# A change to a kernel

A Trainium2 kernel in Tile for eight cores. Each change is traced through the code before it is run; then its result is given, and at the end why.

## The inputs

From the reference program:

~~~python
D_MODEL = 1024
BATCH = 1
SEQ = 1024
DEPTH = 1
HEAD_DIM = 64
ATTN_Q_HEADS = D_MODEL // (2 * HEAD_DIM)
ATTN_KV_HEADS = ATTN_Q_HEADS // 4
ATTN_GROUP = ATTN_Q_HEADS // ATTN_KV_HEADS
ATTN_WIDTH = ATTN_Q_HEADS * HEAD_DIM
KV_WIDTH = ATTN_KV_HEADS * HEAD_DIM
WINDOW = 128
BLOCK = 128
ROPE_THETA = 500000.0
ROT_DIM = HEAD_DIM // 4
RWKV_HEADS = D_MODEL // (2 * HEAD_DIM)
RWKV_WIDTH = RWKV_HEADS * HEAD_DIM
DECAY_RANK = 64
ICLR_RANK = 64
GATE_RANK = 128
N_BRANCH = 2
D_FF = 4 * D_MODEL
PLE_DIM = 256
NORM_EPS = 1e-6
GN_EPS = 64e-5
O_Q = 0
O_K = O_Q + ATTN_WIDTH
O_V = O_K + KV_WIDTH
O_RWKV = O_V + KV_WIDTH
RWKV_COLS = 3 * RWKV_WIDTH + DECAY_RANK + ICLR_RANK + GATE_RANK
O_GATE = O_RWKV + RWKV_COLS
IN_COLS = O_GATE + N_BRANCH * D_MODEL
kernel_name = 'hybrid_swa_rwkv7_encoder'
~~~

The reference program's inputs, by name, type and shape, before any split over the cores:

~~~text
x: bfloat16 [1, 1024, 1024]
p: bfloat16 [1, 1, 1024, 256]
norm_mix: bfloat16 [1, 1024]
w_in: bfloat16 [1, 1024, 4608]
shift_mu: bfloat16 [1, 1792]
q_norm: bfloat16 [1, 64]
k_norm: bfloat16 [1, 64]
sink: bfloat16 [1, 8]
w0: bfloat16 [1, 2, 512]
w2: bfloat16 [1, 2, 64, 512]
a0: bfloat16 [1, 2, 512]
a2: bfloat16 [1, 2, 64, 512]
g2: bfloat16 [1, 128, 512]
k_k: bfloat16 [1, 512]
k_a: bfloat16 [1, 512]
r_k: bfloat16 [1, 2, 8, 64]
lnx_w: bfloat16 [1, 512]
lnx_b: bfloat16 [1, 512]
w_up_attn: bfloat16 [1, 512, 1024]
w_up_rwkv: bfloat16 [1, 512, 1024]
w_out: bfloat16 [1, 1024, 1024]
norm_ffn: bfloat16 [1, 1024]
w_ff1: bfloat16 [1, 1024, 4096]
w_ff2: bfloat16 [1, 4096, 1024]
norm_ple: bfloat16 [1, 1024]
w_ple_gate: bfloat16 [1, 1024, 1024]
w_ple: bfloat16 [1, 256, 1024]
~~~

## The kernel

This version passes the check below. Parts that the changes do not touch are left out, as marked.

~~~python
import math
import contextlib
import numpy as np
import ml_dtypes
import concourse.bass as bass
from concourse import mybir
BF = mybir.dt.bfloat16
F32 = mybir.dt.float32
I32 = mybir.dt.int32
OP = mybir.AluOpType
AF = mybir.ActivationFunctionType
AX = mybir.AxisListType
ALL = ("core_a", "core_b", "hbm")
GROUPS = [list(range(8))]
NB = ml_dtypes.bfloat16
def input_shard_spec():
    return {
        "p": (None, None, ALL, None),
        "w0": (None, None, ALL),
        "w2": (None, None, None, ALL),
        "a0": (None, None, ALL),
        "a2": (None, None, None, ALL),
# ... lines 23 to 28 left out
def _tables():
    ident = np.eye(128, dtype=np.float32)
# ... lines 31 to 37 left out
    NT = np.where(same & lt, -1.0, 0.0)
    N = NT.T
# ... lines 40 to 42 left out
    masku = np.concatenate([NT, NT, N, Mr, Mr], 1)
# ... lines 44 to 65 left out
def kernel(tc, ins, outs):
# ... lines 67 to 69 left out
    V, A, G, T, S = nc.vector, nc.scalar, nc.gpsimd, nc.tensor, nc.sync
    consts_np, am_np, rope_np = _tables()
    consts_d = nc.inline_tensor(consts_np, name="consts_t")
    am_d = nc.inline_tensor(am_np, name="am_t")
    rope_d = nc.inline_tensor(rope_np, name="rope_t")
    pid = nc.partition_id()
    def mm(o, l, r, start=True, stop=True):
        return T.matmul(o, lhsT=l, rhs=r, start=start, stop=stop)
    cp_state = [0]
    def evac(o, i):
        cp_state[0] += 1
        if cp_state[0] % 2:
            A.activation(o, i, AF.Copy)
        else:
            V.tensor_copy(o, i)
    with tc.sbuf_pool(name="cst", bufs=1) as cst, \
# ... lines 86 to 91 left out
         contextlib.ExitStack() as es:
        def rpool(nm):
            return tc.sbuf_pool(name=nm, bufs=1, side="right", reuse_waits="tile")
        def lpool(nm):
            return tc.sbuf_pool(name=nm, bufs=1, side="left", reuse_waits="tile")
        def rsqrt_small(src, n, nm):
            y = act.tile([128, n], F32, name=nm + "_y")
            t = act.tile([128, n], F32, name=nm + "_t")
            V.tensor_scalar(y[:].bitcast(I32), src.bitcast(I32), -0.5, 1597463007.0, OP.mult, OP.add)
            for _ in range(2):
                V.tensor_tensor(t[:], y[:], y[:], OP.mult)
                V.scalar_tensor_tensor(t[:], t[:], -0.5, src, OP.mult, OP.mult)
                V.scalar_tensor_tensor(y[:], t[:], 1.5, y[:], OP.add, OP.mult)
            return y
        with rpool("p1") as p1:
            pE_g = lpool("pE")
            pE = pE_g.__enter__()
            pz_g = rpool("pz")
            pz = pz_g.__enter__()
            def zoff(t_):
                V.memset(t_[0:64, :, 64:128], 0.0)
                V.memset(t_[64:128, :, 0:64], 0.0)
            hT = pE.tile([128, 8, 1280], BF, name="hT")
            V.memset(hT[:, :, 0:128], 0.0)
            V.memset(hT[:, :, 1152:1280], 0.0)
            Abd = p1.tile([128, 16, 128], BF, name="Abd")
            Bbd = p1.tile([128, 16, 128], BF, name="Bbd")
            Kbd = p1.tile([128, 16, 128], BF, name="Kbd")
            GTs = p1.tile([128, 16, 128], BF, name="GTs")
            W1g = [p1.tile([128, 4, 128], BF, name="W1g%d" % i) for i in range(2)]
            for t_ in (Abd, Bbd, Kbd, GTs, W1g[0], W1g[1]):
                zoff(t_)
            zero = cst.tile([128, 128], BF, name="zero")
            V.memset(zero[:], 0.0)
            ones = cst.tile([128, 128], BF, name="ones")
            V.memset(ones[:], 1.0)
            xts = []
            for b in range(8):
                xt_ = pE.tile([128, 1024], BF, name="xt", tag="xt", bufs=8)
                S.dma_start(out=xt_[:], in_=ins["x"][0, b * 128:(b + 1) * 128, :])
                xts.append(xt_)
            cc = cst.tile([128, 128 + 64 + 512 + 512], BF, name="cc")
            A.dma_start(out=cc[:], in_=consts_d[:, :])
            ident = cc[:, 0:128]
            istack = cc[:, 128:192]
            masku = cc[:, 192:704]
            tri = cc[:, 704:1216].rearrange("p (d c) -> p d c", d=2)
            gmix = cst.tile([128, 8], BF, name="gmix")
            A.dma_start(out=gmix[:], in_=ins["norm_mix"][0, :].rearrange("(kt p) -> p kt", p=128))
            wr = pE.tile([128, 8, 384], BF, name="wr")
            G.memset(wr[:, :, 320:384], 0.0)
            S.dma_start(out=wr[:, :, 128:256], in_=w_in[0, :, 2304:2432].rearrange("(kt p) c -> p kt c", p=128))
            for j, dst in ((0, 0), (1, 64), (2, 256)):
                S.dma_start(out=wr[:, :, dst:dst + 64],
                            in_=w_in[0, :, bass.ds(pid * 64 + 768 + j * 512, 64)].rearrange("(kt p) c -> p kt c", p=128))
            mub = cst.tile([128, 4], BF, name="mub")
            G.memset(mub[:], 0.0)
            smu = ins["shift_mu"]
            w2a = cst.tile([65, 128], BF, name="w2a")
            a2a = cst.tile([128, 128], BF, name="a2a")
            G.memset(a2a[0:64, :], 0.0)
            pc = cst.tile([128, 4], BF, name="pc")
            lnb = cst.tile([128, 2, 64], BF, name="lnb")
            def col(ap):
                return ap.unsqueeze(1)
            G.dma_start(out=mub[:, 1:2], in_=col(smu[0, 1536:1664]))
# ... lines 158 to 171 left out
            def bigA():
                return wp.tile([128, 8, 1024], BF, name="bigA", tag="bigA", bufs=2)
            def ldw(t, src, n=1024, gate=False):
                for kh in range(2):
                    i_ = S.dma_start(out=t[:, kh * 4:kh * 4 + 4, 0:n],
                                     in_=src[kh * 512:kh * 512 + 512].rearrange("(kt p) c -> p kt c", p=128))
                    if gate and kh == 0:
                        tc.add_manual_dep(i_.ins, gate_dma.ins.name,
                                          mybir.DependencyInfo(mybir.DependencyClass.Sync, mybir.DependencyReason.DATA),
                                          reason="small loads first")
                return t
            wqkv = ldw(bigA(), w_in[0, :, 0:768], 768, gate=True)
            rop = cst.tile([128, 3, 16], F32, name="rop")
            G.dma_start(out=rop[:], in_=rope_d[bass.ds(pid * 128, 384), :].rearrange("(b q) c -> q b c", q=128))
            qkn = cst.tile([128, 2, 64], BF, name="qkn")
            G.dma_start(out=qkn[:, 0, :], in_=ins["q_norm"][0:1, :].broadcast_to([128, 64]))
            G.dma_start(out=qkn[:, 1, :], in_=ins["k_norm"][0:1, :].broadcast_to([128, 64]))
            amk = cst.tile([128, 384], BF, name="amk")
            G.dma_start(out=amk[:], in_=am_d[bass.ds(pid, 1), :, :].rearrange("o q k -> q (o k)"))
            snk = cst.tile([128, 8], BF, name="snk")
            G.dma_start(out=snk[:], in_=ins["sink"][0:1, :].broadcast_to([128, 8]))
            xo = act.tile([128, 1024], BF, name="xo")
            G.dma_start(out=xo[:], in_=ins["x"][0, bass.ds(pid * 128, 128), :])
            po = act.tile([128, 256], BF, name="po")
            G.dma_start(out=po[:], in_=ins["p"][0, 0])
            gff = cst.tile([128, 8], BF, name="gff")
            G.dma_start(out=gff[:], in_=ins["norm_ffn"][0, :].rearrange("(kt p) -> p kt", p=128))
            gpl = cst.tile([128, 8], BF, name="gpl")
            G.dma_start(out=gpl[:], in_=ins["norm_ple"][0, :].rearrange("(kt p) -> p kt", p=128))
            wgl = wp.tile([128, 8, 128], BF, name="wgl")
            S.dma_start(out=wgl[:], in_=w_in[0, :, 2432:2560].rearrange("(kt p) c -> p kt c", p=128))
            wg = [ldw(bigA(), w_in[0, :, 2560:3584])]
            wple = wp.tile([128, 2, 1024], BF, name="wple")
            S.dma_start(out=wple[:], in_=ins["w_ple"][0].rearrange("(kt p) c -> p kt c", p=128))
            g2t = wp.tile([128, 512], BF, name="g2t")
            S.dma_start(out=g2t[:], in_=ins["g2"][0])
            wg.append(ldw(bigA(), w_in[0, :, 3584:4608]))
            gm32 = cst.tile([128, 8], F32, name="gm32")
            V.tensor_copy(gm32[:], gmix[:])
            mh = cst.tile([128, 4], F32, name="mh")
            m1 = cst.tile([128, 4], F32, name="m1")
            pf = cst.tile([128, 4], F32, name="pf")
            def derive_mu(a, b):
                V.tensor_scalar(mh[:, a:b], mub[:, a:b], 0.5, None, OP.mult)
                V.tensor_scalar(m1[:, a:b], mub[:, a:b], -1.0, 1.0, OP.mult, OP.add)
            ssx = act.tile([128, 8], F32, name="ssx")
            for rr in range(2):
                for b in range(rr * 4, rr * 4 + 4):
                    if b % 2 == 0:
                        junk = pE.tile([128, 1024], BF, name="junkA")
                        A.activation(junk[:], xts[b][:], AF.Square, accum_out=ssx[:, b:b + 1])
                    else:
                        junk2 = pE.tile([128, 1024], BF, name="junkV")
                        V.tensor_tensor_reduce(junk2[:], xts[b][:], xts[b][:], 1.0, 0.0, OP.mult, OP.add, ssx[:, b:b + 1])
                sx = act.tile([128, 4], F32, name="sx%d" % rr)
# ... lines 227 to 234 left out
                for k2 in range(4):
                    pt = psb.tile([128, 2, 512], BF, name="pt", tag="b")
# ... lines 237 to 241 left out
                    for kk in range(2):
                        kt = k2 * 2 + kk
                        dst = hT[:, kt, 128 + rr * 512:128 + rr * 512 + 512]
                        if kk == 0:
                            A.activation(dst, pt[:, kk, :], AF.Copy, scale=gm32[:, kt:kt + 1])
                        else:
                            V.tensor_scalar(dst, pt[:, kk, :], gm32[:, kt:kt + 1], None, OP.mult)
            zp = []
            for g in range(3):
                z = pz.tile([128, 1026], BF, name="z%d" % g)
                V.memset(z[:, 0:1], 0.0)
                V.memset(z[:, 1025:1026], 0.0)
                zp.append(z)
            for g in (1, 0, 2):
                for rr in range(2):
                    pzz = psz.tile([128, 512], F32, name="pzz", tag="z")
                    for kt in range(8):
                        mm(pzz[:], wr[:, kt, g * 128:(g + 1) * 128], hT[:, kt, 128 + rr * 512:128 + rr * 512 + 512],
                           kt == 0, kt == 7)
                    evac(zp[g][:, 1 + rr * 512:1 + rr * 512 + 512], pzz[:])
            ho = act.tile([128, 8, 384], BF, name="ho")
            V.tensor_copy(ho[:], hT[:, :, bass.ds(pid * 128, 384)])
            pE_g.__exit__(None, None, None)
            pZ_g = lpool("pZ")
            pZ = pZ_g.__enter__()
            def tmp(nm):
                return pZ.tile([128, 1024], BF, name=nm, tag="tmp", bufs=3)
            def shift(g):
                z = zp[g]
                s_ = tmp("zs%d" % g)
                V.tensor_tensor(s_[:], z[:, 0:1024], z[:, 2:1026], OP.add)
                t_ = tmp("zt%d" % g)
                V.tensor_scalar(t_[:], z[:, 1:1025], m1[:, g:g + 1], None, OP.mult)
                m_ = (p1 if g == 2 else pZ).tile([128, 1024], BF, name="zm%d" % g)
                V.scalar_tensor_tensor(m_[:], s_[:], mh[:, g:g + 1], t_[:], OP.mult, OP.add)
                return m_
            derive_mu(1, 2)
            zwa = shift(1)
            thw = pZ.tile([65, 1024], BF, name="thw")
            G.memset(thw[64:65, :], 1.0)
            A.activation(thw[0:64, :], zwa[0:64, :], AF.Tanh)
            lwt = pZ.tile([128, 8, 128], BF, name="lwt")
            for hb in range(2):
                pw = psb.tile([128, 4, 128], F32, name="pw", tag="b")
                for b in range(4):
                    mm(pw[:, b, :], thw[:, (hb * 4 + b) * 128:(hb * 4 + b + 1) * 128], w2a[:])
                lwf = pZ.tile([128, 4, 128], F32, name="lwf", tag="lwf", bufs=2)
# ... lines 289 to 292 left out
            V.tensor_scalar(pf[:, 1:2], pc[:, 2:3], 0.5, None, OP.mult)
            V.tensor_scalar(pf[:, 2:3], pc[:, 2:3], -0.5, 1.0, OP.mult, OP.add)
            V.tensor_copy(pf[:, 3:4], pc[:, 1:2])
            ath = pZ.tile([128, 1024], BF, name="ath")
            for hb in range(2):
                pa = psb.tile([128, 512], F32, name="pa", tag="b")
                mm(pa[:], a2a[:], zwa[:, hb * 512:(hb + 1) * 512])
                A.activation(ath[:, hb * 512:(hb + 1) * 512], pa[:], AF.Tanh, bias=pf[:, 0:1], scale=0.5)
            derive_mu(0, 1)
            zrk = shift(0)
            Ep = pZ.tile([128, 1024], BF, name="Ep")
            Ex = pZ.tile([128, 1024], BF, name="Ex")
            Em = pZ.tile([128, 1024], BF, name="Em")
            PCc = act.tile([128, 16], F32, name="PCc")
            PCs = act.tile([128, 16], F32, name="PCs")
            nPC = act.tile([128, 16], F32, name="nPC")
            for b2 in range(4):
                pl = psb.tile([128, 2, 2, 128], F32, name="pl", tag="b")
# ... lines 311 to 328 left out
            rd = pZ.tile([128, 1024], BF, name="rd")
            kd = pZ.tile([128, 1024], BF, name="kd")
            V.tensor_copy(kd[0:64, :], zrk[64:128, :])
            V.tensor_copy(kd[64:128, :], zrk[64:128, :])
            kk0 = tmp("kk0")
            V.tensor_scalar(kk0[:], kd[:], pf[:, 3:4], None, OP.mult)
            sq = tmp("sq")
            V.tensor_tensor(sq[:], kk0[:], kk0[:], OP.mult)
            pn = psb.tile([128, 8], F32, name="pn", tag="b")
            for b in range(8):
                mm(pn[:, b:b + 1], sq[:, b * 128:(b + 1) * 128], ones[:, 0:1])
            nsq = act.tile([128, 8], F32, name="nsq")
            V.tensor_scalar(nsq[:], pn[:], 0.5, 1e-24, OP.mult, OP.max)
            nrm = rsqrt_small(nsq[:], 8, "nrm")
            V.tensor_copy(rd[0:64, :], zrk[0:64, :])
            V.tensor_copy(rd[64:128, :], zrk[0:64, :])
            dg = pZ.tile([128, 8, 128], BF, name="dg")
            for b in range(8):
                V.tensor_scalar(dg[:, b, :], ident, nrm[:, b:b + 1], None, OP.mult)
            kkn = pZ.tile([128, 1024], BF, name="kkn")
            for hb in range(2):
                pb = psb.tile([128, 512], F32, name="pb", tag="b")
                mm(pb[:], ones[:], dg[:, hb * 4:hb * 4 + 4, :].rearrange("p a b -> p (a b)"))
                V.tensor_tensor(kkn[:, hb * 512:(hb + 1) * 512], pb[:], kk0[:, hb * 512:(hb + 1) * 512], OP.mult)
            kf = tmp("kf")
            V.tensor_scalar(kf[:], ath[:], pf[:, 1:2], pf[:, 2:3], OP.mult, OP.add)
            kdir = pZ.tile([128, 1024], BF, name="kdir")
            V.tensor_tensor(kdir[:], kd[:], kf[:], OP.mult)
            aa = tmp("aa")
            V.tensor_scalar(aa[:], ath[:], 0.5, 0.5, OP.mult, OP.add)
            bb_ = pZ.tile([128, 1024], BF, name="bb_")
            V.tensor_tensor(bb_[:], kkn[:], aa[:], OP.mult)
            Rst = p1.tile([128, 1024], BF, name="Rst")
            def c3(t, d):
                return t[d * 64:d * 64 + 64, :].rearrange("p (c t) -> p c t", c=16)
            for d in range(2):
                sl = slice(d * 64, d * 64 + 64)
                V.tensor_tensor(Abd[sl, :, sl], c3(kkn, d), c3(Ex, d), OP.mult)
                V.tensor_tensor(Bbd[sl, :, sl], c3(bb_, d), c3(Em, d), OP.mult)
                V.tensor_tensor(Kbd[sl, :, sl], c3(kdir, d), c3(Em, d), OP.mult)
            V.tensor_tensor(Rst[:], rd[:], Ep[:], OP.mult)
            derive_mu(2, 3)
            zv = shift(2)
            rk = p1.tile([128, 1024], BF, name="rk")
            G.tensor_tensor(rk[:], rd[:], kdir[:], OP.mult)
            zvd = pZ.tile([128, 16, 2, 64], BF, name="zvd")
            for dd in range(2):
                V.tensor_copy(zvd[:, :, dd, :], zv[:].rearrange("p (c t) -> p c t", c=16))
            vt = p1.tile([128, 16, 64], BF, name="vt")
            for hb in range(2):
                pv8 = psb.tile([128, 8, 64], F32, name="pv8", tag="b")
                for i in range(8):
                    mm(pv8[:, i, :], zvd[:, hb * 8 + i].rearrange("p a b -> p (a b)"), ident[:, 0:64])
                evac(vt[:, hb * 8:hb * 8 + 8, :], pv8[:])
            pZ_g.__exit__(None, None, None)
            wpB_g = lpool("wpB")
            wpB = wpB_g.__enter__()
            es.push(wpB_g)
            def bigB():
                return wpB.tile([128, 8, 1024], BF, name="bigB", tag="bigB", bufs=3)
# ... lines 389 to 400 left out
            RpT = p1.tile([128, 16, 64], BF, name="RpT")
            HPs = p1.tile([128, 16, 64], F32, name="HPs")
            U0 = p1.tile([128, 16, 64], BF, name="U0")
            mr = p1.tile([128, 16, 128], BF, name="mr")
            Xn = p1.tile([128, 16, 64], BF, name="Xn")
            G.memset(Xn[0:64, 0, :], 0.0)
            G.memset(Xn[64:128, 15, :], 0.0)
            px8 = psx.tile([128, 8, 64], F32, name="px8", tag="x")
            cur_s = [None, None]
            def chain(s):
                if s == 0:
                    cb = p1.tile([128, 64], BF, name="cb", tag="cb", bufs=3)
                    G.tensor_copy(cb[:], HPs[:, 0, :])
                    cf = HPs[:, 0, :]
                else:
                    pb_, pf_ = cur_s
                    px = px8[:, s % 8, :]
                    mm(px, GTs[:, s, :], pb_)
                    u_ = p1.tile([128, 64], F32, name="cu", tag="cu", bufs=2)
                    V.scalar_tensor_tensor(u_[:], pf_, PCs[:, s:s + 1], HPs[:, s, :], OP.mult, OP.add)
                    cb = p1.tile([128, 64], BF, name="cb", tag="cb", bufs=3)
                    V.scalar_tensor_tensor(cb[:], px, nPC[:, s:s + 1], u_[:], OP.mult, OP.add)
                    cf_ = p1.tile([128, 64], F32, name="cf", tag="cf", bufs=2)
                    V.scalar_tensor_tensor(cf_[:], px, nPC[:, s:s + 1], u_[:], OP.mult, OP.add)
                    cf = cf_[:]
                cur_s[0], cur_s[1] = cb[:], cf
                G.tensor_copy(Xn[0:64, s + 1, :], cb[0:64])
                G.tensor_copy(Xn[64:128, 14 - s, :], cb[64:128])
            ev = [0]
            def bal(o, i):
                A.activation(o, i, AF.Copy)
            def group(g):
                ch = [2 * g, 2 * g + 1, 14 - 2 * g, 15 - 2 * g]
                W1 = W1g[g % 2]
                ms = pM.tile([128, 4, 384], BF, name="ms", tag="ms", bufs=2)
                for i, c in enumerate(ch):
                    csl = slice(c * 64, c * 64 + 64)
                    pm = psb.tile([128, 512], F32, name="pm", tag="b")
                    mm(pm[:, 0:128], Bbd[:, c, :], Abd[:, c, :])
                    mm(pm[:, 128:256], Kbd[:, c, :], Abd[:, c, :])
                    mm(pm[:, 256:384], Abd[:, c, :], Bbd[:, c, :])
                    mm(pm[:, 384:448], Bbd[:, c, :], Rst[:, csl])
                    mm(pm[:, 448:512], Kbd[:, c, :], Rst[:, csl])
                    V.tensor_tensor(ms[:, i, :], pm[:, 0:384], masku[:, 0:384], OP.mult)
                    V.tensor_tensor(mr[:, c, :], pm[:, 384:512], masku[:, 384:512], OP.mult)
                zb = psz.tile([128, 4, 128], F32, name="zb", tag="z")
                for i, c in enumerate(ch):
                    mm(zb[:, i, 0:64], Abd[:, c, :], istack)
                for i, c in enumerate(ch):
                    mm(zb[:, i, 64:128], ms[:, i, 128:256], vt[:, c, :])
                QT = lambda i: ms[:, i, 0:128]
                Q = lambda i: ms[:, i, 256:384]
                Zc = pM.tile([128, 4, 128], BF, name="Zc", tag="Zc", bufs=4)
                V.tensor_copy(Zc[:], zb[:])
                for lv in range(6):
                    zb = psz.tile([128, 4, 128], F32, name="zb", tag="z")
                    for i in range(4):
                        mm(zb[:, i, :], QT(i), Zc[:, i, :])
                    if lv < 5:
                        Zn = pM.tile([128, 4, 128], BF, name="Zc", tag="Zc", bufs=4)
                        V.tensor_tensor(Zn[:], zb[:], Zc[:], OP.add)
                        Zc = Zn
                    if lv < 4:
                        nxs = []
                        for h in range(2):
                            pq = psb.tile([128, 2, 256], F32, name="pq", tag="b")
# ... lines 467 to 469 left out
                            nx = pM.tile([128, 2, 256], BF, name="nx", tag="nx", bufs=6)
                            bal(nx[:], pq[:])
                            nxs.append(nx)
                        QT = lambda i, nxs=nxs: nxs[i // 2][:, i % 2, 0:128]
                        Q = lambda i, nxs=nxs: nxs[i // 2][:, i % 2, 128:256]
                    elif lv == 4:
                        pq = psb.tile([128, 4, 128], F32, name="pq4", tag="b")
                        for i in range(4):
                            mm(pq[:, i, :], Q(i), QT(i))
                        nx4 = pM.tile([128, 4, 128], BF, name="nx4", tag="nx4", bufs=2)
                        bal(nx4[:], pq[:])
                        QT = lambda i, nx4=nx4: nx4[:, i, :]
                tk = []
                for nm, src in (("tB", Bbd), ("tK", Kbd)):
                    pk = psb.tile([128, 4, 128], F32, name="pk", tag="b")
                    for i, c in enumerate(ch):
                        mm(pk[:, i, :], src[:, c, :], ident)
                    t_ = pM.tile([128, 4, 128], BF, name=nm, tag=nm, bufs=2)
                    bal(t_[:], pk[:])
                    tk.append(t_)
                V.tensor_tensor(W1[0:64, :, 0:64], zb[0:64, :, 0:64], Zc[0:64, :, 0:64], OP.add)
                V.tensor_tensor(W1[64:128, :, 64:128], zb[64:128, :, 0:64], Zc[64:128, :, 0:64], OP.add)
                V.tensor_tensor(U0[:, 4 * g:4 * g + 4, :], zb[:, :, 64:128], Zc[:, :, 64:128], OP.add)
                for h in range(2):
                    pg = psb.tile([128, 2, 256], F32, name="pg", tag="b")
# ... lines 495 to 509 left out
                    V.tensor_tensor(RpT[:, 4 * g + h * 2:4 * g + h * 2 + 2, :],
                                    Rst[:, c * 64:(c + 2) * 64].rearrange("p (a b) -> p a b", a=2),
                                    pg[:, :, 128:192], OP.subtract)
            pos = {}
            for g in range(4):
                for i, c in enumerate([2 * g, 2 * g + 1, 14 - 2 * g, 15 - 2 * g]):
                    pos[c] = 4 * g + i
            for g in range(4):
                group(g)
                chain(2 * g)
                chain(2 * g + 1)
# ... lines 521 to 523 left out
            pbn = psb.tile([128, 8], F32, name="pbn", tag="b")
            for b in range(8):
                mm(pbn[:, b:b + 1], rk[:, b * 128:(b + 1) * 128], pc[:, 3:4])
            bon = act.tile([128, 8], F32, name="bon")
            V.tensor_copy(bon[:], pbn[:])
            pvt = psb.tile([128, 8, 64], F32, name="pvt", tag="b")
            for b in range(8):
                mm(pvt[:, b, :], zv[:, b * 128:(b + 1) * 128], ident[:, 0:64])
            bvf = pY.tile([128, 8, 64], F32, name="bvf")
            V.tensor_tensor(bvf[:], pvt[:], bon[:].unsqueeze(2).broadcast_to([128, 8, 64]), OP.mult)
            bv = pY.tile([128, 8, 64], BF, name="bv")
            V.tensor_tensor(bv[:], bvf[:], lnb[:, 1, :].unsqueeze(1).broadcast_to([128, 8, 64]), OP.add)
            py = psz.tile([128, 8, 64], F32, name="py", tag="z")
            mm(py[:].rearrange("p a b -> p (a b)"), zero[:], masku, True, False)
            def yreg(c):
                return py[(c % 2) * 64:(c % 2) * 64 + 64, c // 2, :]
            for c in list(range(0, 16, 2)) + list(range(1, 16, 2)):
# ... lines 541 to 546 left out
            ysq = pY.tile([128, 8, 64], F32, name="ysq")
            A.activation(ysq[:], py[:], AF.Square)
            st2 = act.tile([128, 2, 8], F32, name="st2")
            V.tensor_reduce(st2[:, 0, :], py[:], AX.X, OP.add)
            V.tensor_reduce(st2[:, 1, :], ysq[:], AX.X, OP.add)
            mean = act.tile([128, 8], F32, name="mean")
            V.tensor_scalar(mean[:], st2[:, 0, :], 1.0 / 64, None, OP.mult)
            msq = act.tile([128, 8], F32, name="msq")
            V.tensor_tensor(msq[:], mean[:], mean[:], OP.mult)
            var = act.tile([128, 8], F32, name="var")
# ... lines 557 to 560 left out
            ysb = pY.tile([128, 8, 64], F32, name="ysb")
            yn = pY.tile([128, 8, 64], BF, name="yn")
            yo = pY.tile([128, 8, 64], BF, name="yo")
# ... lines 564 to 567 left out
            pyt = psb.tile([64, 8, 128], BF, name="pyt", tag="b")
            for b in range(8):
                T.transpose(pyt[:, b, :], yo[:, b, :], ident)
            ysend = pY.tile([64, 8, 128], BF, name="ysend")
            V.tensor_copy(ysend[:], pyt[:])
            ry = act.tile([64, 8, 128], BF, name="ry")
# ... lines 574 to 579 left out
            pq_ = psf.tile([128, 512], F32, name="pq_", tag="f")
            for kt in range(8):
                mm(pq_[:], hq(kt), wqkv[:, kt, 0:512], kt == 0, kt == 7)
            qk = act.tile([128, 14, 64], F32, name="qk")
            A.activation(qk[:, 0:8, :], pq_[:].rearrange("p (h d) -> p h d", h=8), AF.Copy)
            vv = act.tile([128, 3, 128], BF, name="vv")
            for b in range(3):
                pkv = psf.tile([128, 256], F32, name="pkv", tag="f")
                for kt in range(8):
                    mm(pkv[:], ho[:, kt, b * 128:(b + 1) * 128], wqkv[:, kt, 512:768], kt == 0, kt == 7)
                V.tensor_copy(qk[:, 8 + 2 * b:10 + 2 * b, :], pkv[:, 0:128].rearrange("p (h d) -> p h d", h=2))
                A.activation(vv[:, b, :], pkv[:, 128:256], AF.Copy)
            qsq = act.tile([128, 14, 64], F32, name="qsq")
            A.activation(qsq[:], qk[:], AF.Square)
            qss = act.tile([128, 14], F32, name="qss")
            V.tensor_reduce(qss[:], qsq[:], AX.X, OP.add)
            V.tensor_scalar(qss[:], qss[:], 1.0 / 64, 1e-6, OP.mult, OP.add)
            qrs = rsqrt_small(qss[:], 14, "qrs")
            V.tensor_scalar(qrs[:, 0:8], qrs[:, 0:8], 0.125, None, OP.mult)
            V.tensor_tensor(qk[:], qk[:], qrs[:].unsqueeze(2).broadcast_to([128, 14, 64]), OP.mult)
            V.tensor_tensor(qk[:, 0:8, :], qk[:, 0:8, :], qkn[:, 0, :].unsqueeze(1).broadcast_to([128, 8, 64]), OP.mult)
            V.tensor_tensor(qk[:, 8:14, :], qk[:, 8:14, :], qkn[:, 1, :].unsqueeze(1).broadcast_to([128, 6, 64]), OP.mult)
            cosb = act.tile([128, 14, 8], F32, name="cosb")
            sinb = act.tile([128, 14, 8], F32, name="sinb")
# ... lines 604 to 607 left out
            rt = act.tile([128, 4, 14, 8], F32, name="rt")
            V.tensor_tensor(rt[:, 0], qk[:, :, 0:8], cosb[:], OP.mult)
            V.tensor_tensor(rt[:, 1], qk[:, :, 8:16], sinb[:], OP.mult)
            V.tensor_tensor(rt[:, 2], qk[:, :, 8:16], cosb[:], OP.mult)
            V.tensor_tensor(rt[:, 3], qk[:, :, 0:8], sinb[:], OP.mult)
            V.tensor_tensor(qk[:, :, 0:8], rt[:, 0], rt[:, 1], OP.subtract)
            V.tensor_tensor(qk[:, :, 8:16], rt[:, 2], rt[:, 3], OP.add)
            qhl = act.tile([128, 8, 2, 64], BF, name="qhl")
            khl = act.tile([128, 6, 2, 2, 64], BF, name="khl")
# ... lines 617 to 621 left out
            qT = act.tile([128, 8, 128], BF, name="qT")
            kT = act.tile([128, 2, 2, 384], BF, name="kT")
            pqt = psf.tile([128, 8, 128], BF, name="pqt", tag="f")
# ... lines 625 to 627 left out
            for w in range(2):
                pkt = psf.tile([128, 2, 384], BF, name="pkt", tag="f")
                for b in range(3):
                    for g in range(2):
                        T.transpose(pkt[:, g, b * 128:(b + 1) * 128],
                                    khl[:, 2 * b + g, w].rearrange("p a b -> p (a b)"), ident)
                A.activation(kT[:, w], pkt[:], AF.Copy)
            mx = act.tile([128, 8], F32, name="mx")
            ngm = act.tile([128, 8], F32, name="ngm")
            sme = act.tile([128, 8], F32, name="sme")
            oraw = act.tile([128, 8, 64], F32, name="oraw")
            for h in range(8):
                pS = psf.tile([128, 384], F32, name="pS", tag="f")
                mm(pS[:], ident, amk[:], True, False)
                mm(pS[:], qT[:, h, :], kT[:, 1, h // 4, :], False, False)
                mm(pS[:], qT[:, h, :], kT[:, 0, h // 4, :], False, True)
                V.tensor_reduce(mx[:, h:h + 1], pS[:], AX.X, OP.max)
                V.tensor_scalar(ngm[:, h:h + 1], mx[:, h:h + 1], snk[:, h:h + 1], -1.0, OP.max, OP.mult)
                Pb = act.tile([128, 384], BF, name="Pb", tag="Pb", bufs=2)
                A.activation(Pb[:], pS[:], AF.Exp, bias=ngm[:, h:h + 1], accum_out=sme[:, h:h + 1])
                pPT = psf.tile([128, 3, 128], BF, name="pPT", tag="f")
                for b in range(3):
                    T.transpose(pPT[:, b, :], Pb[:, b * 128:(b + 1) * 128], ident)
                PT = act.tile([128, 3, 128], BF, name="PT", tag="PT", bufs=2)
                evac(PT[:], pPT[:])
                pO = psf.tile([128, 64], F32, name="pO", tag="f")
                for b in range(3):
                    mm(pO[:], PT[:, b, :], vv[:, b, (h // 4) * 64:(h // 4) * 64 + 64], b == 0, b == 2)
                evac(oraw[:, h, :], pO[:])
            sk = act.tile([128, 8], F32, name="sk")
            V.tensor_tensor(sk[:], snk[:], ngm[:], OP.add)
# ... lines 659 to 661 left out
            ao = act.tile([128, 512], BF, name="ao")
            V.tensor_tensor(ao[:].rearrange("p (h d) -> p h d", h=8), oraw[:],
                            sk[:].unsqueeze(2).broadcast_to([128, 8, 64]), OP.mult)
            pat = psf.tile([128, 4, 128], BF, name="pat", tag="f")
            for k in range(4):
                T.transpose(pat[:, k, :], ao[:, k * 128:(k + 1) * 128], ident)
            aoT = act.tile([128, 4, 128], BF, name="aoT")
            V.tensor_copy(aoT[:], pat[:])
            gth = act.tile([128, 2048], BF, name="gth")
            for n in range(4):
                pgt = psf.tile([128, 512], F32, name="pgt", tag="f")
# ... lines 673 to 675 left out
            pgl = psf.tile([128, 130], F32, name="pgl", tag="f")
            for kt in range(8):
                mm(pgl[:], wgl[:, kt, :], ho[:, kt, 127:257], kt == 0, kt == 7)
            zg = act.tile([128, 130], F32, name="zg")
            A.activation(zg[:], pgl[:], AF.Copy)
            derive_mu(3, 4)
            zgs = act.tile([128, 128], F32, name="zgs")
            V.tensor_tensor(zgs[:], zg[:, 0:128], zg[:, 2:130], OP.add)
            zgt = act.tile([128, 128], F32, name="zgt")
# ... lines 685 to 687 left out
            sg = act.tile([128, 128], BF, name="sg")
            V.tensor_scalar(sg[:], zgt[:], 0.5, 0.5, OP.mult, OP.add)
            gsb = act.tile([64, 8, 128], BF, name="gsb")
            for hh in range(2):
                pgg = psf.tile([64, 4, 128], F32, name="pgg", tag="f")
# ... lines 693 to 695 left out
            ppt = psf.tile([128, 2, 128], BF, name="ppt", tag="f")
            for k in range(2):
                T.transpose(ppt[:, k, :], po[:, k * 128:(k + 1) * 128], ident)
            pT = act.tile([128, 2, 128], BF, name="pT")
            V.tensor_copy(pT[:], ppt[:])
            pwh = act.tile([128, 1024], BF, name="pwh")
            for n in range(2):
                pp = psf.tile([128, 512], F32, name="pp", tag="f")
# ... lines 704 to 706 left out
            mg0 = act.tile([128, 1024], BF, name="mg0")
            for n in range(2):
                pu = psf.tile([128, 512], F32, name="pu", tag="f")
# ... lines 710 to 712 left out
            rwT = act.tile([128, 4, 128], BF, name="rwT")
# ... lines 714 to 717 left out
        with rpool("p2") as p2:
            mgb = p2.tile([128, 1024], BF, name="mgb")
            mg1 = p2.tile([128, 1024], F32, name="mg1")
            for n in range(2):
                sl = slice(n * 512, n * 512 + 512)
                pu = psb.tile([128, 512], F32, name="pu2", tag="b")
# ... lines 724 to 727 left out
            def transp(src, g, nm):
                dst = p2.tile([128, 8, 128], BF, name=nm)
                p_ = psf.tile([128, 8, 128], BF, name="ptt", tag="f")
                for k in range(8):
                    T.transpose(p_[:, k, :], src[:, k * 128:(k + 1) * 128], ident)
                if g is None:
                    V.tensor_copy(dst[:], p_[:])
                else:
                    V.tensor_tensor(dst[:], p_[:], g[:].unsqueeze(2).broadcast_to([128, 8, 128]), OP.mult)
                return dst
            mT = transp(mgb, None, "mT")
            x1 = p2.tile([128, 1024], F32, name="x1")
            x1b = p2.tile([128, 1024], BF, name="x1b")
            for n in range(2):
                sl = slice(n * 512, n * 512 + 512)
                po2 = psb.tile([128, 512], F32, name="po2", tag="b")
# ... lines 744 to 748 left out
            jk = p2.tile([128, 1024], F32, name="jk")
            s1 = p2.tile([128, 2], F32, name="s1")
            A.activation(jk[:], x1[:], AF.Square, accum_out=s1[:, 0:1])
            V.tensor_scalar(s1[:, 1:2], s1[:, 0:1], 1.0 / 1024, 1e-6, OP.mult, OP.add)
            r2 = p2.tile([128, 1], F32, name="r2")
            V.reciprocal(r2[:], s1[:, 1:2])
            hid = p2.tile([128, 32, 128], BF, name="hid")
            for f4 in range(8):
                pf1 = psb.tile([128, 4, 128], F32, name="pf1", tag="b")
# ... lines 758 to 761 left out
                rl = p2.tile([128, 4, 128], F32, name="rl", tag="rl", bufs=2)
                A.activation(rl[:], pf1[:], AF.Relu)
                V.tensor_tensor(hid[:, f4 * 4:f4 * 4 + 4, :], rl[:], rl[:], OP.mult)
            x2 = p2.tile([128, 1024], F32, name="x2")
            x2b = p2.tile([128, 1024], BF, name="x2b")
            pfs = [psz.tile([128, 512], F32, name="pf2", tag="z") for _ in range(2)]
# ... lines 768 to 775 left out
            s2 = p2.tile([128, 2], F32, name="s2")
# ... lines 777 to 780 left out
            ob = p2.tile([128, 1024], BF, name="ob")
            for n in range(2):
                sl = slice(n * 512, n * 512 + 512)
                pgp = psb.tile([128, 512], F32, name="pgp", tag="b")
                for k in range(8):
                    mm(pgp[:], x2T[:, k, :], wpg[:, k, sl], k == 0, k == 7)
                th = p2.tile([128, 512], F32, name="th", tag="th", bufs=2)
# ... lines 788 to 790 left out
            every = p2.tile([128, 8, 1024], BF, name="every")
# ... lines 792 to 797 left out
~~~

## The check

Each version is built for the chip and then run in the instruction-level simulator with its race detector on. The run must end, and the outputs must be finite and agree with the reference within bounds. A version can fail by a data race, a semaphore race, a deadlock, NaN or inf, wrong values, a read of memory that it has not written, or a refusal by the build. The simulator fills memory that was never written with NaN and refuses most reads of bytes that still belong to an earlier tile. Tile gives a tile its slot at its first write; tiles of one tag take their slots in the order in which the code first writes them, while other ready work may be reordered; a deadlock over slots is found when the kernel is built.

## Change 1, to the kernel above

~~~diff
--- before.py
+++ after.py
@@ -112,15 +112,11 @@
                 V.memset(t_[0:64, :, 64:128], 0.0)
                 V.memset(t_[64:128, :, 0:64], 0.0)
             hT = pE.tile([128, 8, 1280], BF, name="hT")
-            V.memset(hT[:, :, 0:128], 0.0)
-            V.memset(hT[:, :, 1152:1280], 0.0)
             Abd = p1.tile([128, 16, 128], BF, name="Abd")
             Bbd = p1.tile([128, 16, 128], BF, name="Bbd")
             Kbd = p1.tile([128, 16, 128], BF, name="Kbd")
             GTs = p1.tile([128, 16, 128], BF, name="GTs")
             W1g = [p1.tile([128, 4, 128], BF, name="W1g%d" % i) for i in range(2)]
-            for t_ in (Abd, Bbd, Kbd, GTs, W1g[0], W1g[1]):
-                zoff(t_)
             zero = cst.tile([128, 128], BF, name="zero")
             V.memset(zero[:], 0.0)
             ones = cst.tile([128, 128], BF, name="ones")
@@ -131,13 +127,13 @@
                 S.dma_start(out=xt_[:], in_=ins["x"][0, b * 128:(b + 1) * 128, :])
                 xts.append(xt_)
             cc = cst.tile([128, 128 + 64 + 512 + 512], BF, name="cc")
-            A.dma_start(out=cc[:], in_=consts_d[:, :])
+            S.dma_start(out=cc[:], in_=consts_d[:, :])
             ident = cc[:, 0:128]
             istack = cc[:, 128:192]
             masku = cc[:, 192:704]
             tri = cc[:, 704:1216].rearrange("p (d c) -> p d c", d=2)
             gmix = cst.tile([128, 8], BF, name="gmix")
-            A.dma_start(out=gmix[:], in_=ins["norm_mix"][0, :].rearrange("(kt p) -> p kt", p=128))
+            S.dma_start(out=gmix[:], in_=ins["norm_mix"][0, :].rearrange("(kt p) -> p kt", p=128))
             wr = pE.tile([128, 8, 384], BF, name="wr")
             G.memset(wr[:, :, 320:384], 0.0)
             S.dma_start(out=wr[:, :, 128:256], in_=w_in[0, :, 2304:2432].rearrange("(kt p) c -> p kt c", p=128))
@@ -246,19 +242,28 @@
                             A.activation(dst, pt[:, kk, :], AF.Copy, scale=gm32[:, kt:kt + 1])
                         else:
                             V.tensor_scalar(dst, pt[:, kk, :], gm32[:, kt:kt + 1], None, OP.mult)
+            V.memset(hT[:, :, 0:128], 0.0)
+            V.memset(hT[:, :, 1152:1280], 0.0)
             zp = []
             for g in range(3):
                 z = pz.tile([128, 1026], BF, name="z%d" % g)
                 V.memset(z[:, 0:1], 0.0)
                 V.memset(z[:, 1025:1026], 0.0)
                 zp.append(z)
+            derive_mu(1, 2)
+            derive_mu(0, 1)
+            derive_mu(2, 3)
+            zt = [pz.tile([128, 1024], BF, name="zt%d" % g) for g in range(3)]
             for g in (1, 0, 2):
                 for rr in range(2):
                     pzz = psz.tile([128, 512], F32, name="pzz", tag="z")
                     for kt in range(8):
                         mm(pzz[:], wr[:, kt, g * 128:(g + 1) * 128], hT[:, kt, 128 + rr * 512:128 + rr * 512 + 512],
                            kt == 0, kt == 7)
-                    evac(zp[g][:, 1 + rr * 512:1 + rr * 512 + 512], pzz[:])
+                    V.tensor_copy(zp[g][:, 1 + rr * 512:1 + rr * 512 + 512], pzz[:])
+                    A.activation(zt[g][:, rr * 512:rr * 512 + 512], pzz[:], AF.Copy, scale=m1[:, g:g + 1])
+            for t_ in (Abd, Bbd, Kbd, GTs, W1g[0], W1g[1]):
+                zoff(t_)
             ho = act.tile([128, 8, 384], BF, name="ho")
             V.tensor_copy(ho[:], hT[:, :, bass.ds(pid * 128, 384)])
             pE_g.__exit__(None, None, None)
@@ -269,13 +274,11 @@
             def shift(g):
                 z = zp[g]
                 s_ = tmp("zs%d" % g)
-                V.tensor_tensor(s_[:], z[:, 0:1024], z[:, 2:1026], OP.add)
-                t_ = tmp("zt%d" % g)
-                V.tensor_scalar(t_[:], z[:, 1:1025], m1[:, g:g + 1], None, OP.mult)
+                (G if g == 2 else V).tensor_tensor(s_[:], z[:, 0:1024], z[:, 2:1026], OP.add)
+                t_ = zt[g]
                 m_ = (p1 if g == 2 else pZ).tile([128, 1024], BF, name="zm%d" % g)
                 V.scalar_tensor_tensor(m_[:], s_[:], mh[:, g:g + 1], t_[:], OP.mult, OP.add)
                 return m_
-            derive_mu(1, 2)
             zwa = shift(1)
             thw = pZ.tile([65, 1024], BF, name="thw")
             G.memset(thw[64:65, :], 1.0)
@@ -298,7 +301,6 @@
                 pa = psb.tile([128, 512], F32, name="pa", tag="b")
                 mm(pa[:], a2a[:], zwa[:, hb * 512:(hb + 1) * 512])
                 A.activation(ath[:, hb * 512:(hb + 1) * 512], pa[:], AF.Tanh, bias=pf[:, 0:1], scale=0.5)
-            derive_mu(0, 1)
             zrk = shift(0)
             Ep = pZ.tile([128, 1024], BF, name="Ep")
             Ex = pZ.tile([128, 1024], BF, name="Ex")
@@ -330,50 +332,60 @@
             kd = pZ.tile([128, 1024], BF, name="kd")
             V.tensor_copy(kd[0:64, :], zrk[64:128, :])
             V.tensor_copy(kd[64:128, :], zrk[64:128, :])
-            kk0 = tmp("kk0")
+            sq = tmp("sq")
+            A.activation(sq[:], kd[:], AF.Square, scale=pf[:, 3:4])
+            kk0 = pZ.tile([128, 1024], BF, name="kk0")
             V.tensor_scalar(kk0[:], kd[:], pf[:, 3:4], None, OP.mult)
-            sq = tmp("sq")
-            V.tensor_tensor(sq[:], kk0[:], kk0[:], OP.mult)
             pn = psb.tile([128, 8], F32, name="pn", tag="b")
             for b in range(8):
                 mm(pn[:, b:b + 1], sq[:, b * 128:(b + 1) * 128], ones[:, 0:1])
             nsq = act.tile([128, 8], F32, name="nsq")
             V.tensor_scalar(nsq[:], pn[:], 0.5, 1e-24, OP.mult, OP.max)
             nrm = rsqrt_small(nsq[:], 8, "nrm")
-            V.tensor_copy(rd[0:64, :], zrk[0:64, :])
-            V.tensor_copy(rd[64:128, :], zrk[0:64, :])
-            dg = pZ.tile([128, 8, 128], BF, name="dg")
-            for b in range(8):
-                V.tensor_scalar(dg[:, b, :], ident, nrm[:, b:b + 1], None, OP.mult)
-            kkn = pZ.tile([128, 1024], BF, name="kkn")
-            for hb in range(2):
-                pb = psb.tile([128, 512], F32, name="pb", tag="b")
-                mm(pb[:], ones[:], dg[:, hb * 4:hb * 4 + 4, :].rearrange("p a b -> p (a b)"))
-                V.tensor_tensor(kkn[:, hb * 512:(hb + 1) * 512], pb[:], kk0[:, hb * 512:(hb + 1) * 512], OP.mult)
+            G.tensor_copy(rd[0:64, :], zrk[0:64, :])
+            G.tensor_copy(rd[64:128, :], zrk[0:64, :])
             kf = tmp("kf")
             V.tensor_scalar(kf[:], ath[:], pf[:, 1:2], pf[:, 2:3], OP.mult, OP.add)
             kdir = pZ.tile([128, 1024], BF, name="kdir")
             V.tensor_tensor(kdir[:], kd[:], kf[:], OP.mult)
             aa = tmp("aa")
-            V.tensor_scalar(aa[:], ath[:], 0.5, 0.5, OP.mult, OP.add)
+            G.tensor_scalar(aa[:], ath[:], 0.5, 0.5, OP.mult, OP.add)
+            dg = pZ.tile([128, 8, 128], BF, name="dg")
+            kkn = pZ.tile([128, 1024], BF, name="kkn")
             bb_ = pZ.tile([128, 1024], BF, name="bb_")
-            V.tensor_tensor(bb_[:], kkn[:], aa[:], OP.mult)
             Rst = p1.tile([128, 1024], BF, name="Rst")
-            def c3(t, d):
-                return t[d * 64:d * 64 + 64, :].rearrange("p (c t) -> p c t", c=16)
-            for d in range(2):
-                sl = slice(d * 64, d * 64 + 64)
-                V.tensor_tensor(Abd[sl, :, sl], c3(kkn, d), c3(Ex, d), OP.mult)
-                V.tensor_tensor(Bbd[sl, :, sl], c3(bb_, d), c3(Em, d), OP.mult)
-                V.tensor_tensor(Kbd[sl, :, sl], c3(kdir, d), c3(Em, d), OP.mult)
-            V.tensor_tensor(Rst[:], rd[:], Ep[:], OP.mult)
-            derive_mu(2, 3)
-            zv = shift(2)
+            def hv(t, h):
+                v_ = t.rearrange("p (q c t) -> p q c t", q=4, c=4)
+                return v_[:, 0::3] if h == 0 else v_[:, 1:3]
+            def hb3(t, h):
+                v_ = t.rearrange("p (q c) t -> p q c t", q=4)
+                return v_[:, 0::3] if h == 0 else v_[:, 1:3]
+            for hf, blks in ((0, (0, 1, 6, 7)), (1, (2, 3, 4, 5))):
+                for n_, b in enumerate(blks):
+                    if n_ % 2:
+                        A.activation(dg[:, hf * 4 + n_, :], ident, AF.Copy, scale=nrm[:, b:b + 1])
+                    else:
+                        V.tensor_scalar(dg[:, hf * 4 + n_, :], ident, nrm[:, b:b + 1], None, OP.mult)
+            for hf in range(2):
+                for d in range(2):
+                    sl = slice(d * 64, d * 64 + 64)
+                    V.tensor_tensor(hb3(Kbd[sl, :, sl], hf), hv(kdir[sl, :], hf), hv(Em[sl, :], hf), OP.mult)
+                pb = psb.tile([128, 512], F32, name="pb", tag="b")
+                mm(pb[:], ones[:], dg[:, hf * 4:hf * 4 + 4, :].rearrange("p a b -> p (a b)"))
+                V.tensor_tensor(hv(kkn[:], hf), pb[:].rearrange("p (q c t) -> p q c t", q=2, c=4), hv(kk0[:], hf), OP.mult)
+                V.tensor_tensor(hv(bb_[:], hf), hv(kkn[:], hf), hv(aa[:], hf), OP.mult)
+                for d in range(2):
+                    sl = slice(d * 64, d * 64 + 64)
+                    V.tensor_tensor(hb3(Abd[sl, :, sl], hf), hv(kkn[sl, :], hf), hv(Ex[sl, :], hf), OP.mult)
+                    V.tensor_tensor(hb3(Bbd[sl, :, sl], hf), hv(bb_[sl, :], hf), hv(Em[sl, :], hf), OP.mult)
+                V.tensor_tensor(hv(Rst[:], hf), hv(rd[:], hf), hv(Ep[:], hf), OP.mult)
+                if hf == 0:
+                    zv = shift(2)
             rk = p1.tile([128, 1024], BF, name="rk")
             G.tensor_tensor(rk[:], rd[:], kdir[:], OP.mult)
             zvd = pZ.tile([128, 16, 2, 64], BF, name="zvd")
-            for dd in range(2):
-                V.tensor_copy(zvd[:, :, dd, :], zv[:].rearrange("p (c t) -> p c t", c=16))
+            V.tensor_copy(zvd[:, :, 0, :], zv[:].rearrange("p (c t) -> p c t", c=16))
+            A.activation(zvd[:, :, 1, :], zv[:].rearrange("p (c t) -> p c t", c=16), AF.Copy)
             vt = p1.tile([128, 16, 64], BF, name="vt")
             for hb in range(2):
                 pv8 = psb.tile([128, 8, 64], F32, name="pv8", tag="b")
@@ -441,8 +453,15 @@
                     mm(pm[:, 256:384], Abd[:, c, :], Bbd[:, c, :])
                     mm(pm[:, 384:448], Bbd[:, c, :], Rst[:, csl])
                     mm(pm[:, 448:512], Kbd[:, c, :], Rst[:, csl])
-                    V.tensor_tensor(ms[:, i, :], pm[:, 0:384], masku[:, 0:384], OP.mult)
-                    V.tensor_tensor(mr[:, c, :], pm[:, 384:512], masku[:, 384:512], OP.mult)
+                    if i % 2 == 0:
+                        V.tensor_tensor(ms[:, i, :], pm[:, 0:384], masku[:, 0:384], OP.mult)
+                        V.tensor_tensor(mr[:, c, :], pm[:, 384:512], masku[:, 384:512], OP.mult)
+                    else:
+                        raw = pM.tile([128, 512], BF, name="raw", tag="raw", bufs=2)
+                        A.activation(raw[:], pm[:], AF.Copy)
+                        G.tensor_tensor(ms[:, i, :], raw[:, 0:384], masku[:, 0:384], OP.mult)
+                        G.tensor_tensor(mr[:, c, :], raw[:, 384:512], masku[:, 384:512], OP.mult)
+                yield
                 zb = psz.tile([128, 4, 128], F32, name="zb", tag="z")
                 for i, c in enumerate(ch):
                     mm(zb[:, i, 0:64], Abd[:, c, :], istack)
@@ -450,14 +469,15 @@
                     mm(zb[:, i, 64:128], ms[:, i, 128:256], vt[:, c, :])
                 QT = lambda i: ms[:, i, 0:128]
                 Q = lambda i: ms[:, i, 256:384]
-                Zc = pM.tile([128, 4, 128], BF, name="Zc", tag="Zc", bufs=4)
+                Zc = pM.tile([128, 4, 128], BF, name="Zc", tag="Zc", bufs=5)
                 V.tensor_copy(Zc[:], zb[:])
+                yield
                 for lv in range(6):
                     zb = psz.tile([128, 4, 128], F32, name="zb", tag="z")
                     for i in range(4):
                         mm(zb[:, i, :], QT(i), Zc[:, i, :])
                     if lv < 5:
-                        Zn = pM.tile([128, 4, 128], BF, name="Zc", tag="Zc", bufs=4)
+                        Zn = pM.tile([128, 4, 128], BF, name="Zc", tag="Zc", bufs=5)
                         V.tensor_tensor(Zn[:], zb[:], Zc[:], OP.add)
                         Zc = Zn
                     if lv < 4:
@@ -467,7 +487,7 @@
                             for i in range(2):
                                 mm(pq[:, i, 0:128], Q(h * 2 + i), QT(h * 2 + i))
                                 mm(pq[:, i, 128:256], QT(h * 2 + i), Q(h * 2 + i))
-                            nx = pM.tile([128, 2, 256], BF, name="nx", tag="nx", bufs=6)
+                            nx = pM.tile([128, 2, 256], BF, name="nx", tag="nx", bufs=8)
                             bal(nx[:], pq[:])
                             nxs.append(nx)
                         QT = lambda i, nxs=nxs: nxs[i // 2][:, i % 2, 0:128]
@@ -479,6 +499,7 @@
                         nx4 = pM.tile([128, 4, 128], BF, name="nx4", tag="nx4", bufs=2)
                         bal(nx4[:], pq[:])
                         QT = lambda i, nx4=nx4: nx4[:, i, :]
+                    yield
                 tk = []
                 for nm, src in (("tB", Bbd), ("tK", Kbd)):
                     pk = psb.tile([128, 4, 128], F32, name="pk", tag="b")
@@ -514,10 +535,23 @@
             for g in range(4):
                 for i, c in enumerate([2 * g, 2 * g + 1, 14 - 2 * g, 15 - 2 * g]):
                     pos[c] = 4 * g + i
-            for g in range(4):
-                group(g)
-                chain(2 * g)
-                chain(2 * g + 1)
+            gens = [group(g) for g in range(4)]
+            next(gens[0])
+            next(gens[0])
+            next(gens[0])
+            nxt = 2
+            live = [0, 1]
+            while live:
+                for g in list(live):
+                    try:
+                        next(gens[g])
+                    except StopIteration:
+                        live.remove(g)
+                        chain(2 * g)
+                        chain(2 * g + 1)
+                        if nxt < 4:
+                            live.append(nxt)
+                            nxt += 1
             pM_g.__exit__(None, None, None)
             pY_g = rpool("pY")
             pY = pY_g.__enter__()
~~~

### Trace

1. Diff, in order.
 - `hT` edge memsets and the six `zoff` calls move later on Vector (`hT`, `Abd`, `Bbd`, `Kbd`, `GTs`, `W1g`).
 - The `cc` and `gmix` loads move from the Activation queue to SP.
 - The three `derive_mu` calls move up. New tiles `zt0..2` in `pz`. Each `pzz` gets two readers.
 - `shift` drops its `zt` temporaries, and group 2 adds on GpSimd.
 - `sq` comes from a Square activation. `kk0` leaves tag `tmp` for its own slot. The `rd` copies and `aa` go to GpSimd.
 - `dg`, `kkn`, `bb_`, `Abd`, `Bbd`, `Kbd`, `Rst` are built in two halves.
 - `group` becomes a generator. New `raw` (2 bufs), `Zc` 4 to 5, `nx` 6 to 8. Two groups interleave.

2. Late memsets. `hT` columns 0:128 and 1152:1280 are zeroed before `V.tensor_copy(ho[:], ...)`, and the projections read only columns 128 to 1151. `zoff` precedes the first diagonal write `hb3(Kbd[sl, :, sl], hf)`. Every byte has a writer before its reader.

3. Is `m1` ready for `scale=m1[:, g:g+1]`? `derive_mu(1,2)`, `(0,1)`, `(2,3)` are all written before the `g` loop. `mub` is first zeroed by `G.memset(mub[:], 0.0)`, and column 1 is loaded by the printed DMA. The loads of columns 0 and 2 fall in left-out lines and are not guessed. The scale is an fp32 pointer, as the ScalarE page of the Trainium skill allows.

4. Two readers of one PSUM bank: `V.tensor_copy(zp[g]...)` and `A.activation(zt[g]...)`. The Trainium skill's PSUM page says that two engines on one bank and quadrant collide even when both read. Both reads name the same tile `pzz`, and Tile's bank-level tracking serializes two engines within a tensor, so this closes. `zt[g]` is `m1*z` for both 512-column halves, which fills the 1024 columns that `shift` reads.

5. Tag `tmp`, three slots. First writes run `zs1, zs0, sq, kf, aa, zs2`. The fourth, `kf`, can take the slot of `zs1`, whose reader is in `shift(1)`. `aa` can take that of `zs0`. `zs2` is written between the halves while `aa` still has a reader in half 1. It needs a third slot, that of `sq`, released by the `pn` matmuls written earlier. No cycle arises.

6. Square: `A.activation(sq[:], kd[:], AF.Square, scale=pf[:, 3:4])` gives `(kd*pf3)^2`, the same as squaring `kk0`. `pf[:, 3:4]` is written earlier. The sum still runs over two copies and is halved.

7. Half indexing. `hv` splits 1024 columns into q=4, c=4, t=64. Half 0 takes `0::3`, that is q=0 and 3: columns 0..255 and 768..1023, blocks 0,1,6,7. That matches `blks`, and `dg[:, hf*4+n_]` lays them out in this order. Half 1 takes q=1,2, blocks 2..5. `pb` viewed as q=2, c=4 agrees. In `Abd`, q=0 is chunks 0..3 and q=3 is chunks 12..15, again the same tokens. All 16 chunks are written.

8. The GpSimd operands `raw`, `ms`, `mr`, `masku`, `ath`, `zrk`, `rd` all sit in SBUF, so none of these is in forbidden PSUM. `rd[64:128] <- zrk[0:64]` moves partitions in a GpSimd copy. The Trainium skill does not say whether that is refused, so no fault is shown there. `rk` then reads `rd` on GpSimd, with Tile's waits between them.

9. Generator schedule. `gens[0]` advances three yields, to after level 0. Each round then moves group 0 and group 1 by one step. Group 0 finishes first, its chains 0 and 1 follow, and group 2 joins. Group 1, three steps behind, finishes next with chains 2 and 3. Group 2 and then group 3 finish in order, so `chain(s)` keeps its sequence.

10. Slots while interleaved.
 - `ms`: two groups live, two slots; group 2 first writes after group 0 has issued its last read.
 - `W1g[g % 2]`: groups 0 and 2 never overlap.
 - `Zc`: each group holds one across a yield and two while stepping, 3 at most, against 5.
 - `nx`: at most 4 for the stepping group plus 2 for the other, 6 against 8.
 - `zb` of level 5 is held over a yield while the other group takes one more. Tag `z` has at least two slots, because `pfs` holds two `pf2` tiles at once.
 No slot cycle appears.

11. Space is the open question: does `pM` still fit beside `wpB`? Printed bytes per partition, small tiles at 32:
 - `cst`: `cc` 2432, `zero` and `ones` 512, `amk` 768, `w2a`, `a2a`, `lnb`, `qkn` 1024, `rop` 192, ten small tiles 320: 5248.
 - `wp`: `bigA` 2 x 16384, `wgl` 2048, `wple` 4096, `g2t` 1024: 39936.
 - `act`: `ho` 6144, `gth` 4096, `qk` and `qsq` 7168, `khl` and `kT` 6144, `Pb` and `PT` 3072, `rt` 1792, seven of 2048 (`xo`, `ry`, `qhl`, `qT`, `oraw`, `gsb`, `pwh`) and `mg0` 16384, `ao`, `aoT`, `rwT` 3072, the rest about 5600: about 53480.
 - `p1`: four of 4096, `HPs` and `mr` 8192, eight 2048-byte amounts (`W1g` pair, `Rst`, `zm2`, `rk`, `vt`, `RpT`, `U0`, `Xn`) 16384, chain tiles 1408: 42368.
 - `wpB`: `bigB` 3 x 16384: 49152.
 These sum to about 190184.

12. `pM` before: `ms` 6144, `Zc` 4096, `nx` 6144, `nx4` 2048, `tB` and `tK` 4096: 22528. The total was about 212712. The Trainium skill's SBUF page gives about 208 KiB usable per partition, 212992 bytes, so the passing kernel fits with only a few hundred bytes left (`pz` must be closed by then).

13. `pM` after: `Zc` 5120 (+1024), `nx` 8192 (+2048), `raw` 2 x 1024 (+2048): 27648, which is 5120 more. The total becomes about 217832, some 4.8 KiB over 212992. Could another removal pay for it? `zt` is in `pz`, and `kk0` and the dropped temporaries are in `pZ`, which exits before `wpB` opens. Nothing in `cst`, `act`, `wp`, `p1` or `wpB` shrinks. Pool openings and the tail of `group` are partly left out, but further tiles there would only add.

14. An earlier stage, for completeness: `pE` has about 47104 printed bytes, and `pz` grows from about 6240 to 12384. With the base of 141032 that is about 200520, which fits. With `pZ` near 45000 the sum is lower still.

15. Weighing: data flow, slot order and bank sharing all close. The one fault found is the 5 KiB growth of `pM` while `bigB` holds 48 KiB. It would be met at the build, before any execution. The doubt is the exact usable limit and the left-out pool lines. The forecast is a build refusal for lack of space.

Verdict before the run: the build refuses it (chance of passing: 40 in 100).

### Result

The version was refused by the build.

~~~text
ValueError: Not enough space for pool "pM" with 27 kb per partition, max_allocated=0 in MemoryType.SB. There was 22.0625 kb per partition left
Pool allocated at kernel.py:454
~~~

## Trying a fix

Steps 11 to 13 found this fault. The message's "27 kb" for "pM" is step 13's 27648 bytes; its 22.0625 kb left is 22592, so 5056 must go. Depth beyond the interleaved groups' needs can pay: `Zc`, `nx`, and `tB`/`tK`, which never span a yield.

~~~diff
--- before.py
+++ after.py
@@ -470,5 +470,5 @@
                 QT = lambda i: ms[:, i, 0:128]
                 Q = lambda i: ms[:, i, 256:384]
-                Zc = pM.tile([128, 4, 128], BF, name="Zc", tag="Zc", bufs=5)
+                Zc = pM.tile([128, 4, 128], BF, name="Zc", tag="Zc", bufs=4)
                 V.tensor_copy(Zc[:], zb[:])
                 yield
@@ -478,5 +478,5 @@
                         mm(zb[:, i, :], QT(i), Zc[:, i, :])
                     if lv < 5:
-                        Zn = pM.tile([128, 4, 128], BF, name="Zc", tag="Zc", bufs=5)
+                        Zn = pM.tile([128, 4, 128], BF, name="Zc", tag="Zc", bufs=4)
                         V.tensor_tensor(Zn[:], zb[:], Zc[:], OP.add)
                         Zc = Zn
@@ -488,5 +488,5 @@
                                 mm(pq[:, i, 0:128], Q(h * 2 + i), QT(h * 2 + i))
                                 mm(pq[:, i, 128:256], QT(h * 2 + i), Q(h * 2 + i))
-                            nx = pM.tile([128, 2, 256], BF, name="nx", tag="nx", bufs=8)
+                            nx = pM.tile([128, 2, 256], BF, name="nx", tag="nx", bufs=6)
                             bal(nx[:], pq[:])
                             nxs.append(nx)
@@ -506,5 +506,5 @@
                     for i, c in enumerate(ch):
                         mm(pk[:, i, :], src[:, c, :], ident)
-                    t_ = pM.tile([128, 4, 128], BF, name=nm, tag=nm, bufs=2)
+                    t_ = pM.tile([128, 4, 128], BF, name=nm, tag=nm, bufs=1)
                     bal(t_[:], pk[:])
                     tk.append(t_)
~~~

The patch saves 1024 for `Zc`, 2048 for `nx` and 2048 for `tB` and `tK`: 22528 bytes against 22592. At most three `Zc` and six `nx` tiles are live, and each group's tail is one step, so a single `tB` and `tK` slot is freed by earlier code. The margin is only 64 bytes, and the build stop may have hidden a second fault, such as one in the GpSimd copies; a pass remains likely. Chance of passing: 82 in 100.

The patched version passed the check.

The run confirms that `pM` now fits and that the two interleaved groups pass with these slot counts; the patched version was not run on a chip. The patch cures the refusal. It gives up the added `Zc` and `nx` slots, and the overlap that second `tB` and `tK` slots allowed between groups. All three savings are needed. The reads of `tB` and `tK` stand in left-out lines, so that one slot of each is enough rests on the run. `nx4`, written at level 4 and last read at level 5, is another place, untested.

## Why change 1 failed

A pool must fit in the bytes left on each partition when it is allocated; this rule comes from the message. Before the change, the smaller slot counts and the absence of `raw` kept `pM` within that room. No later release helps, because the pool asks for its whole size at once while `wpB` and the resident pools are open.

On a chip. The build refuses this version, so no program exists and nothing reaches a chip.

The trace in hindsight. Steps 12 and 13 decided it: `pM` grows by 5120 bytes in an almost full partition, and their 22528 and 27648 are right.

Step 6's "the same as squaring `kk0`" holds only up to rounding: `kk0` is rounded to bf16 before the old code squares it, while the activation scales and squares in fp32. This has no part in the refusal.

Step 11's printed counts hold: its eight 2048-byte amounts make 16384 bytes, so `p1` is 42368 and the sum about 190184. Step 12's "a few hundred bytes left" is 64 by the message. Step 13's "some 4.8 KiB over" is 4.73 KiB by its own sum (4840 bytes) and 4.9375 KiB by the message.

The base of 190184 rested on an estimate of the small `act` tiles, left-out lines and an approximate limit: taken from 212992, the message's 22592 bytes would put it at 190400, 216 more. The message settles the space left, and shows no larger `pM` from the left-out lines of `group`. The patched version brings `pM` back to 22528 bytes with `raw` kept, and its pass agrees with this count and with step 10's finding of no slot cycle, at smaller counts than step 10 took.

To carry over. When a change adds slots or tiles to a pool opened beside large resident pools, total the growth in bytes, set it against the room left there, and check whether any pool still open there shrinks; tiles freed in a pool already closed give nothing back.
